# A change to a kernel

A Trainium2 kernel in raw Bass. Each change is traced through the code before it is run; then its result is given, and at the end why.

## The inputs

From the reference program:

~~~python
D_MODEL = 1024
BATCH = 1
SEQ = 256
DEPTH = 2
GRID_W = 64
CTX_LEN = 256
HEAD_DIM = 64
EPS = 1e-6
NEG = -1e30
FOURIER_WIDTH = D_MODEL // 2
FOURIER_GROUPS = 4
FOURIER_GROUP_CH = FOURIER_WIDTH // FOURIER_GROUPS
WIN_Q_HEADS = (D_MODEL // 2) // HEAD_DIM
WIN_KV_HEADS = 2
WIN_RADIUS = 128
WIN_BLOCK = 128
EV_IN_WIDTH = FOURIER_WIDTH + (WIN_Q_HEADS + 2 * WIN_KV_HEADS) * HEAD_DIM
EV_OUT_WIDTH = FOURIER_WIDTH + WIN_Q_HEADS * HEAD_DIM
NA_HEADS = D_MODEL // HEAD_DIM
NA_KH = 8
NA_KW = 16
ROPE_THETA = 10000.0
ROPE_FREQS = HEAD_DIM // 4
D_FF = ((8 * D_MODEL // 3 + 255) // 256) * 256
N_EVEN = (DEPTH + 1) // 2
N_ODD = DEPTH // 2
DEPTH_2 = 1
N_META = 16
D_HY = 512
HY_GROUPS = 8
HY_SHORT = 3
HY_EMB = 33
HY_BANDS = (HY_EMB - 1) // 2
HY_FFN = 64
HY_TARGET = 1e-2
HY_DECAY_HI = 0.3
HY_DECAY_LO = 1.5
D_RG = 1024
RG_HEADS = 8
RG_HEAD_DIM = D_RG // RG_HEADS
RG_CONV = 4
RG_C = 8.0
PEER_HEADS = 8
N_KEYS = 128
N_EXPERTS = N_KEYS * N_KEYS
D_KEY = 256
def setup_inputs(seed=0):
    out = dict(first_inputs(seed))
    for name, value in second_inputs(seed + 1).items():
        if name != "x":
            out[name + "_2"] = value
    return out
def setup_inputs(seed=0):
    import zlib
    import numpy as np
    out = dict(_drawn_inputs(seed))
    spreads = {}
    factors = {'norm1_g': 5.924,
     'norm2_g': 3.662,
     'ev_q_norm': 8.0,
     'ev_k_norm': 8.0,
     'ev_sink': 8.0,
     'od_q_norm': 8.0,
     'od_k_norm': 8.0,
     'od_rel_bias': 8.0,
     'g_final_2': 24.985,
     'b_gate_2': 54.832,
     'hy_freq_2': 37.477,
     'rg_gate_b_2': 200.0,
     'g_ffn_2': 200.0,
     'meta_2': 8.0,
     'g_mix_2': 8.0,
     'hy_conv_b_2': 8.0,
     'hy_w1_2': 2.699,
     'hy_b1_2': 2.699,
     'hy_w2_2': 2.814,
     'hy_b2_2': 3.702,
     'hy_w3_2': 2.704,
     'hy_b3_2': 3.581,
     'rg_conv_b_2': 64.0,
     'rg_gate_w_2': 18.192,
     'rg_lambda_2': 60.672}
    for name, (base, spread) in spreads.items():
        noise = np.random.default_rng([zlib.crc32(name.encode()), seed]).standard_normal(out[name].shape)
        drawn = base * np.exp(spread * noise) if base else spread * noise
        out[name] = __import__('jax').numpy.asarray(drawn.astype(out[name].dtype))
    for name, factor in factors.items():
        out[name] = (out[name] * factor).astype(out[name].dtype)
    return out
~~~

## The kernel

This version passes the check below. Parts that the changes do not touch are left out, as marked.

~~~python
from contextlib import ExitStack
import numpy as np
import concourse.bass as bass
from concourse import mybir
F32 = mybir.dt.float32
F32R = mybir.dt.float32r
U32 = mybir.dt.uint32
ALU = mybir.AluOpType
ACT = mybir.ActivationFunctionType
AX = mybir.AxisListType.X
P = 128
D = 1024
DC = D // P
L = 256
C = 256
T = L + C
QT = L // P
FF = 2816
FC = FF // P
# ... lines 20 to 23 left out
LT = META + L
# ... lines 25 to 31 left out
KEYS = 128
PH = 8
TOPK = 16
RING = 6
PARTS = 3
# ... lines 37 to 39 left out
STREAM = [("ada0a", 16), ("ev_in", 10), ("ada0b", 32), ("ada1a", 16), ("ev_out", 8), ("ffn_gu0", 2 * FC), ("ffn_d0", FC),
          ("od_in", 24), ("ada1b", 32), ("od_out", 8), ("ffn_gu1", 2 * FC), ("ffn_d1", FC),
          ("w_in2a", 16), ("rg_gate0", 2), ("w_in2b", 12), ("rg_gate1", 2), ("w_in2c", 16), ("rg_out", 8),
          ("hy_out", 4), ("w_out2", 8), ("wq", 16), ("peer", 2 * KEYS)]
SLOT = {}
_at = 0
for _n, _c in STREAM:
# ... lines 47 to 52 stand in the diff
TILE = {}
_at = 0
for _n, _c in TILES:
    TILE[_n] = _at
    _at += _c
# ... lines 58 to 62 left out
for _n, _c in PARAMS:
# ... lines 64 to 67 left out
H0 = 4096
P0 = 8192
SQ0 = 20480
R0 = 26624
# ... lines 72 to 74 left out
COS0 = 40960
SIN0 = 41472
MASKO0 = 41984
SMALL0 = 42496
# ... lines 79 to 111 left out
TAIL0 = 32768
# ... lines 113 to 115 left out
for _n, _c in SMALLS:
# ... lines 117 to 126 left out
NSMALL = SP0 + 96 - SMALL0
ATT = [dict(pairs=4, qt=4), dict(pairs=8, qt=2)]
UNITS = 32
# ... lines 130 to 142 stand in the diff
        bank = [ctx.enter_context(nc.psum_tensor(f"bank{i}", [P, 512], F32)) for i in range(8)]
        def sem(name):
            return ctx.enter_context(nc.semaphore(name))
        def view(at, *dims, parts=P):
            n = int(np.prod(dims))
            if at >= SMALL0:
                v = small_zone[0:parts, at - SMALL0:at - SMALL0 + n]
            elif at >= TAIL0:
                assert at + n <= SMALL0
                v = tail_zone[0:parts, at - TAIL0:at - TAIL0 + n]
            else:
                assert at + n <= TAIL0
                v = main_zone[0:parts, at:at + n]
            if len(dims) == 2:
                return v.rearrange("p (a b) -> p a b", a=dims[0])
            if len(dims) == 3:
                return v.rearrange("p (a b c) -> p a b c", a=dims[0], b=dims[1])
            if len(dims) == 4:
                return v.rearrange("p (a b c d) -> p a b c d", a=dims[0], b=dims[1], c=dims[2])
            return v
        def small(name):
            return view(SMALL0 + SM[name], dict(SMALLS)[name])
        def par(name, i, parts=P):
            return view(PAR0 + PAR[name] + i, 1, parts=parts)
        ident, ones, block64, perm, iota = (small(n) for n in ("ident", "ones", "block", "perm", "iota"))
        landed = [sem(f"weights_landed{r}") for r in range(RING)]
        blocks_used = sem("weight_blocks_used")
        params_in = sem("params_in")
        x_in = sem("x_in")
        even_in = sem("even_tables_in")
        bias_in = sem("bias_in")
        hyena_in = sem("hyena_tables_in")
        meta_in = sem("meta_tokens_in")
# ... lines 176 to 184 left out
        scaled_ready = sem("scaled_ready")
        normed = sem("normed")
        x_ready = sem("x_ready")
        tile_ready = sem("tile_ready")
        tile_free = sem("tile_free")
# ... lines 190 to 198 left out
        qk_normed = sem("qk_normed")
        rot_ready = sem("rotated_ready")
        rot_read = sem("rotated_read")
        cos_ready = sem("cos_part_ready")
# ... lines 203 to 210 left out
        rsum_ready = sem("rsum_reciprocal_ready")
        probs_ready = sem("probs_ready")
# ... lines 213 to 215 left out
        o_copied = sem("attention_out_copied")
# ... lines 217 to 252 left out
        oh1 = sem("first_one_hot_ready")
        oh2 = sem("second_one_hot_ready")
# ... lines 255 to 260 stand in the diff
        parts_begun = sem("expert_blocks_begun")
        w_hi = sem("weight_high_parts")
        w_lo = sem("weight_low_parts")
# ... lines 264 to 274 left out
        out_done = sem("out_done")
        X = view(X0, DC, T)
# ... lines 277 to 284 stand in the diff
        silu_c = view(CS_0, DC, 2)
        PR = view(PR0, 44, LT)
        norms = [
            dict(src=X, n=T, out=H, sq=view(SQ0, DC, T), layer=0, which=0),
            dict(src=X, n=T, out=H, sq=view(SQ0, DC, T), layer=0, which=1),
            dict(src=X, n=T, out=H, sq=view(SQ0, DC, T), layer=1, which=0),
            dict(src=X[:, :, 0:L], n=L, out=H[:, :, 0:L], sq=view(SQ0, DC, L), layer=1, which=1),
# ... lines 292 to 294 left out
        def halves(n):
            return [(0, L, 0), (L, T, 1)][:n // L]
        projections = [view(P0, 10, T), view(P0, 24, T)]
# ... lines 298 to 300 left out
        att_e = view(SQ0 + 1040, 2, 520)
        att_pt = view(SQ0 + 2080, 2, 4, P)
        mask_e = view(MASKE0, 4, T)
        bias = view(BIAS0, QT, 16, L)
        mask_o = view(MASKO0, QT, L)
        stat = view(ST0, 4, 2 * UNITS)
# ... lines 307 to 318 left out
        def evacuated(eng, name, count):
            eng.wait_ge(tile_free, TILE[name] + count)
# ... lines 321 to 353 stand in the diff
            sp.wait_ge(out_done, 16 * QT)
        @block.tensor
        def _(pe):
            def weights(s, i=None):
                v = 16 * (s // RING + 1)
                pe.wait_ge(landed[s % RING], v if i is None else i * 16 + v)
                return ring[:, (s % RING) * 1024:(s % RING + 1) * 1024].rearrange("p (k m) -> p k m", k=8)
            def bank_of(n, i=None):
                if n >= LB:
                    pe.wait_ge(tile_free, n - LB + 1 if i is None else i * RING + (n - LB + 1))
                return bank[n % LB]
            def project(name, count, rhs, w, start=0, until=None):
                s0, n0 = SLOT[name], TILE[name]
                def tile(j, i=None):
                    wb = weights(s0 + j, i)
                    o = bank_of(n0 + j, i)
                    for k in range(DC):
                        mm = pe.matmul(o[:, 0:w], wb[:, k, :], rhs[:, k, :], start=(k == 0), stop=(k == DC - 1))
                        if k == 0:
                            mm.then_inc(blocks_used, 1)
                    mm.then_inc(tile_ready, 1)
                if start or until:
                    for j in range(start, until or count):
                        tile(j)
                    return
                rounds = count // RING
                if rounds >= 2:
                    with pe.Fori(0, rounds) as i:
                        for j in range(RING):
                            tile(j, i)
                    rest = range(rounds * RING, count)
                else:
                    rest = range(count)
                for j in rest:
                    tile(j)
            def packed(name, tiles, chunks, rhs, w):
                for m in range(tiles):
                    o = bank_of(TILE[name] + m)
                    for k in range(chunks):
                        b = m * chunks + k
                        if b % 8 == 0:
                            wb = weights(SLOT[name] + b // 8)
                        mm = pe.matmul(o[:, 0:w], wb[:, b % 8, :], rhs(m, k), start=(k == 0), stop=(k == chunks - 1))
                        if b % 8 == 0:
                            mm.then_inc(blocks_used, 1)
                    mm.then_inc(tile_ready, 1)
            def ada(name, j, col, signal=False):
                wb = weights(SLOT[name] + j)
# ... lines 402 to 463 left out
            def v_turn(l):
                pr = projections[l]
                c0, n, done = [(9, 1, 0), (16, 8, 1)][l]
# ... lines 467 to 473 left out
            def attention(l):
# ... lines 475 to 489 left out
                def turn(i):
                    pe.wait_ge(probs_ready, u0 + i + 1)
# ... lines 492 to 497 left out
                def values(i):
                    pair, qt, half = us[i]
                    pe.wait_ge(pt_copied, u0 + i + 1)
                    if i >= 2:
                        pe.wait_ge(o_copied, u0 + i - 1)
# ... lines 503 to 506 left out
                for i in range(UNITS + 3):
                    if i < UNITS:
                        scores(i)
                        n = len(fill[l])
                        for f in fill[l][i * n // UNITS:(i + 1) * n // UNITS]:
                            ada(*f)
                    if 0 <= i - 2 < UNITS:
                        turn(i - 2)
# ... lines 515 to 526 stand in the diff
                ada("ada0a", j, 2 * j, j == 15)
            norm(0)
            pe.wait_ge(normed, 1)
            project("ev_in", 10, H, T)
# ... lines 531 to 539 left out
            pe.wait_ge(normed, 3)
# ... lines 541 to 550 left out
            pe.wait_ge(normed, 5)
# ... lines 552 to 559 left out
            def rg_gates(d):
                pe.wait_ge(xc_ready, d + 1)
                name = f"rg_gate{d}"
                for m in range(16):
                    o = bank_of(TILE[name] + m)
                    if m % 8 == 0:
                        wb = weights(SLOT[name] + m // 8)
# ... lines 567 to 573 left out
            def dft(n):
                kind, f = n // 3, n % 3
                src = [ut, ut, ks[:, 0], ks[:, 1]][kind]
# ... lines 577 to 678 left out
            gate_tokens()
            with pe.Fori(1, L // 16) as i:
# ... lines 681 to 690 stand in the diff
                                       start=(k == 0 and n == 0), stop=(k == DC - 1 and n == 2))
                        if k == 0 and n == 0:
                            mm.then_inc(parts_begun, 1)
# ... lines 694 to 704 stand in the diff
                mm.then_inc(acc_ready if last else ev_used, 1)
            up(0, 0)
# ... lines 707 to 709 left out
            with pe.Fori(1, KEYS // 3) as i:
# ... lines 711 to 718 left out
        def _(act):
            links = [0]
            def link(ins):
                links[0] += 1
                ins.then_inc(act_chain, 1)
                act.wait_ge(act_chain, links[0])
            def norm(k):
# ... lines 726 to 728 left out
                elif k == 4:
                    act.wait_ge(x_ready, 1)
                    act.wait_ge(meta_in, 16)
                else:
                    evacuated(act, ["ev_out", "ffn_d0", "od_out", "", "w_out2"][k - 1], DC)
# ... lines 734 to 740 stand in the diff
                            shift = MOD[:, d["layer"], 24 * d["which"] + c, s:s + 1]
                            last = act.activation(d["out"][:, c, a:b], d["out"][:, c, a:b], ACT.Identity, bias=shift)
                    last.then_inc(normed, 1)
            def tile(name, j):
                act.wait_ge(tile_ready, TILE[name] + j + 1)
                return bank[(TILE[name] + j) % LB]
# ... lines 747 to 754 left out
            def v_copy(l):
                act.wait_ge(qk_ready, l + 1)
                n, done = [(1, 0), (8, 1)][l]
                for j in range(n):
                    act.wait_ge(vt_ready, done + j + 1)
                    act.activation(V[l][:, :, j, :], bank[2 + (done + j) % 2][:, :].rearrange("p (k n) -> p k n", k=4),
                                   ACT.Copy).then_inc(vt_copied, 1)
            def attention(l):
                u0 = l * UNITS
                for i in range(UNITS + 2):
                    if i < UNITS:
                        act.wait_ge(rowmax_ready, u0 + i + 1)
                        if i >= 2:
                            act.wait_ge(pt_ready, u0 + i - 1)
                        act.activation(att_e[:, i % 2, 0:T + 1], att_s[:, i % 2, 0:T + 1], ACT.Exp,
                                       bias=stat[:, 1, u0 + i:u0 + i + 1],
                                       accum_out=stat[:, 2, u0 + i:u0 + i + 1]).then_inc(exp_ready, 1)
                    j = i - 2
                    if 0 <= j < UNITS:
                        act.wait_ge(pt_ready, u0 + j + 1)
                        if j >= 2:
# ... lines 776 to 787 stand in the diff
            for j in range(10):
                b = tile("ev_in", j)
                last = act.activation(projections[0][:, j, :], b[:, :], ACT.Copy)
                last.then_inc(tile_free, 1)
            for u in range(9):
                if u < 8:
# ... lines 794 to 796 left out
                    act.activation(view(SQ0 + 4096 + 512 * (u % 2), 512), bank[4 + u % 2][:, :], ACT.Copy).then_inc(f1_copied, 1)
                if u >= 1:
                    v = u - 1
                    act.wait_ge(f2_ready, v + 1)
                    act.activation(H[:, v // 2, (v % 2) * L:(v % 2 + 1) * L], bank[6 + v % 2][:, 0:L], ACT.Copy).then_inc(f2_copied, 1)
            qk_norm(0)
# ... lines 803 to 809 stand in the diff
                last = act.activation(projections[1][:, j, :], b[:, :], ACT.Copy)
                last.then_inc(tile_free, 1)
            qk_norm(1)
# ... lines 813 to 819 stand in the diff
            ut, uf, kf = view(UT0, 3, HY), view(UF0, 2, 3, HY), view(KF0, 2, 3, HY)
            def split2(a, b):
                for j in range(a, b):
                    name, first = [("w_in2a", 0), ("w_in2b", 16), ("w_in2c", 28)][(j >= 16) + (j >= 28)]
                    p = tile(name, j - first)[:, 0:LT]
# ... lines 825 to 832 left out
                    last.then_inc(tile_free, 1)
            def gate_tiles(d):
                if d == 1:
                    act.wait_ge(scanned, 1)
                for m in range(16):
                    p = tile(f"rg_gate{d}", m)[:, 0:LT]
                    act.activation([RG, IG][m // 8][:, m % 8, :], p, ACT.Sigmoid,
                                   bias=par("rgb", 16 * d + m)).then_inc(tile_free, 1)
# ... lines 841 to 856 left out
            sp = view(SP0, 6, 16)
# ... lines 858 to 878 left out
            for m in range(DC):
                p = tile("rg_out", m)
                act.activation(MG[:, m, :], p[:, 0:L], ACT.Copy).then_inc(tile_free, 1)
            for tt in range(3):
                act.wait_ge(ut_ready, tt + 1)
                act.activation(ut[0:TTW[tt], tt, :], bank[6 + tt % 2][0:TTW[tt], :], ACT.Copy).then_inc(ut_copied, 1)
# ... lines 885 to 888 left out
            act.wait_ge(normed, 6)
            for j in range(16):
                b = tile("wq", j)
                last = act.activation(q[:, j, :], b[:, 0:L], ACT.Copy)
                last.then_inc(tile_free, 1)
            s = view(S0, 8, 512)
            for n in range(8):
                act.wait_ge(ks_ready, n + 1)
                act.activation(s[:, n, :], bank[4 + n % 2][:, :], ACT.Copy).then_inc(ks_copied, 1)
# ... lines 898 to 900 left out
            for n, at in enumerate((E1T0, E2T0, GT0)):
                act.wait_ge(picks_t, n + 1)
                act.activation(view(at, L), bank[4 + n][:, 0:L], ACT.Copy).then_inc(picks_copied, 1)
            gates = view(0, KEYS, L)
            act.wait_ge(n2_split, 1)
            with act.Fori(0, L // 16) as i:
                for g in range(4):
                    act.wait_ge(gate_psum, i * 4 + (g + 1))
                    act.activation(gates[:, :, bass.ds(i * 16 + 4 * g, 4)].rearrange("p e t -> p t e"),
# ... lines 910 to 945 stand in the diff
                act.wait_ge(ysq_ready, n + 1)
            act.wait_ge(yvar_ready, 1)
            act.activation(stat[:, 1, 0:QT], stat[:, 1, 0:QT], ACT.Sqrt).then_inc(ystd_ready, 1)
        @block.vector
        def _(dve):
            links = [0]
            def link(ins):
                links[0] += 1
                ins.then_inc(dve_chain, 1)
                dve.wait_ge(dve_chain, links[0])
# ... lines 956 to 959 left out
            def stt(o, a, s, b, op0, op1):
                return dve.scalar_tensor_tensor(out=o, in0=a, scalar=s, in1=b, op0=op0, op1=op1)
            def tt_(o, a, b, op):
                return dve.tensor_tensor(o, a, b, op)
            def mods(l, which):
                a, b = [(0, 16), (16, 48)][which]
                dve.wait_ge(ada_ready, 2 * l + which + 1)
# ... lines 967 to 972 left out
            def norm(k):
# ... lines 974 to 976 left out
                ts(rstd[:, 0:n], bank[6][:, 0:n], 1.0 / D, EPS, ALU.mult, ALU.add).then_inc(var_ready, 1)
                dve.wait_ge(std_ready, k + 1)
# ... lines 979 to 990 stand in the diff
            def qk_norm(l):
                base = sum(QKN[:l])
                for j, (c, w, off) in enumerate(qk_chunks(l)):
                    dve.wait_ge(qk_sums, base + j + 1)
                    ts(view(R0 + off, w), bank[4 + (base + j) % 2][:, 0:w], 1.0 / HD, EPS, ALU.mult, ALU.add).then_inc(qk_sums_read, 1)
# ... lines 996 to 1004 left out
                last.then_inc(qk_normed, 1)
# ... lines 1006 to 1010 left out
                dve.wait_ge(cos_ready, 1)
                tt_(projections[0][:, 4:9, :], view(R0, 5, T), view(SQ0, 5, T), ALU.add).then_inc(qk_ready, 1)
            def attention(l):
                u0 = l * UNITS
                us = list(units(l))
                if l == 1:
                    dve.wait_ge(exp_ready, UNITS)
                    link(dve.memset(att_s[:, :, T:T + 1], NEG))
                for i in range(UNITS + 3):
                    if i < UNITS:
                        pair, qt, half = us[i]
                        s = att_s[:, i % 2]
                        b = bank[i % 2]
                        dve.wait_ge(scores_ready, u0 + i + 1)
                        if i >= 2:
                            dve.wait_ge(exp_ready, u0 + i - 1)
                        if l == 0:
                            dve.tensor_copy(s[:, T:T + 1], par("sink", pair + 4 * half))
                            last = stt(s[:, 0:T], b[:, 0:T], HD ** -0.5, mask_e[:, qt, :], ALU.mult, ALU.add)
                        else:
                            if i == 0:
                                dve.wait_ge(bias_masked, 1)
                            ts(s[:, L:T], b[:, L:T], HD ** -0.5, None, ALU.mult)
                            last = stt(s[:, 0:L], b[:, 0:L], HD ** -0.5, bias[:, qt, 2 * pair + half, :], ALU.mult, ALU.add)
                        last.then_inc(scores_read, 1)
                        dve.wait_ge(scores_read, u0 + i + 1)
                        u = u0 + i
                        link(dve.tensor_reduce(stat[:, 0, u:u + 1], s[:, 0:T + 1], AX, ALU.max))
                        ts(stat[:, 1, u:u + 1], stat[:, 0, u:u + 1], -1.0, None, ALU.mult).then_inc(rowmax_ready, 1)
                    j = i - 1
                    if 0 <= j < UNITS:
                        dve.wait_ge(exp_ready, u0 + j + 1)
                        dve.reciprocal(stat[:, 3, u0 + j:u0 + j + 1], stat[:, 2, u0 + j:u0 + j + 1]).then_inc(rsum_ready, 1)
                    j = i - 3
                    if 0 <= j < UNITS:
                        pair, qt, half = us[j]
                        h = slice(64 * half, 64 * half + 64)
                        dve.wait_ge(o_ready, u0 + j + 1)
                        dve.tensor_copy(H[h, MIXC[l] + pair, qt * P:(qt + 1) * P], bank[4 + j % 2][h, 0:P]).then_inc(o_copied, 1)
            def residual(name, l, chunk, w):
                for m in range(DC):
                    b = tile(name, m)
# ... lines 1053 to 1064 stand in the diff
            qk_norm(0)
            attention(0)
            mods(0, 1)
# ... lines 1068 to 1083 stand in the diff
            sp = view(SP0, 6, 16)
            lam = view(PAR0 + PAR["rlam"], 16)
            link(ts(sp[:, 0, :], lam, -1.0, None, ALU.mult))
            tt_(sp[:, 0, :], sp[:, 0, :], lam, ALU.min).then_inc(lam_neg, 1)
            dve.wait_ge(lam_exp, 1)
            link(ts(sp[:, 2, :], sp[:, 1, :], 2.0, None, ALU.add))
# ... lines 1090 to 1124 left out
            def rg_scan(d):
                dve.wait_ge(mult_ready, d + 1)
                first = slice(0, 1) if d == 0 else slice(LT - 1, LT)
# ... lines 1128 to 1273 left out
            tt_(GV, GV, GS.unsqueeze(2).broadcast_to([P, NP, TOPK]), ALU.mult).then_inc(picks_ready, 1)
            link(dve.tensor_copy(n2p[:, 0], N2))
            tt_(n2p[:, 1], N2, n2p[:, 0].bitcast(F32), ALU.subtract).then_inc(n2_split, 1)
# ... lines 1277 to 1280 left out
            def rows(i=None):
                def col(v, j, n=1):
                    return v[:, j:j + n] if i is None else v[:, bass.ds(i * 16 + j, n)]
                for g in range(2):
                    if i is not None:
                        dve.wait_ge(gate_psum, i * 4 + (2 * g - 2))
                    tt_(one2[:, 8 * g:8 * g + OWN2, :], col(e2, 8 * g, OWN2).unsqueeze(2).broadcast_to([P, OWN2, P]),
                        iota.unsqueeze(1).broadcast_to([P, OWN2, P]), ALU.is_equal).then_inc(oh2, 1)
# ... lines 1289 to 1291 left out
            with dve.Fori(1, L // 16) as i:
                rows(i)
# ... lines 1294 to 1304 stand in the diff
                g = gates[:, e, :] if i is None else gates[:, bass.ds(i * 3 + e, 1), :].rearrange("p a t -> p (a t)")
                tt_(p, p, g, ALU.mult).then_inc(a_full, 1)
                dve.wait_ge(a_full, e + 1 if i is None else i * 3 + (e + 1))
                if i is not None:
                    dve.wait_ge(ev_used, i * 3 + (e - 2))
                elif e >= 3:
                    dve.wait_ge(ev_used, e - 2)
# ... lines 1312 to 1333 stand in the diff
            dve.wait_ge(ystd_ready, 1)
            link(dve.reciprocal(stat[:, 1, 0:QT], stat[:, 1, 0:QT]))
# ... lines 1336 to 1342 left out
        def _(pool):
            pool.dma_start(view(SMALL0, NSM), t["smalls"][:, :]).then_inc(params_in, 16)
            pool.dma_start(view(PAR0, NPAR), t["params"][:, :]).then_inc(params_in, 16)
            pool.dma_start(X[:, :, 0:L], t["xT"].rearrange("(c p) n -> p c n", p=P)).then_inc(x_in, 16)
            pool.dma_start(X[:, :, L:T], t["ctxT"].rearrange("(c p) n -> p c n", p=P)).then_inc(x_in, 16)
            pool.dma_start(view(DFTE0, 1280), t["dft_even"][:, :]).then_inc(even_in, 16)
# ... lines 1349 to 1354 stand in the diff
                    r0 = 3 - (2 * qt + qr)
                    pool.dma_start(bias[64 * qr:64 * qr + 64, qt, :, :],
                                   t["rel_bias"][:, :, r0 * 64:(r0 + 4) * 64].rearrange("h q k -> q h k")).then_inc(bias_in, 16)
            pool.wait_ge(bias_in, 16 * 5)
            for qt in range(QT):
# ... lines 1360 to 1375 stand in the diff
            pool.wait_ge(x_ready, 1)
            pool.dma_start(view(FCOS0, 3 * FQ), t["dft_cos"][:, :]).then_inc(hyena_in, 16)
            pool.dma_start(view(FSIN0, 3 * FQ), t["dft_sin"][:, :]).then_inc(hyena_in, 16)
            pool.dma_start(view(ICOS0, 3 * LT), t["idft_cos"][:, :]).then_inc(hyena_in, 16)
            pool.dma_start(view(ISIN0, 3 * LT), t["idft_sin"][:, :]).then_inc(hyena_in, 16)
            pool.dma_start(view(KF0, 2 * 3 * HY), t["decay"][:, :]).then_inc(hyena_in, 16)
            pool.dma_start(view(FILT0, LT, parts=EMB), t["hyena_z"][:, :]).then_inc(hyena_in, 16)
            pool.dma_start(view(FILT0 + LT, HF, parts=EMB), t["hy_w1"][:, :]).then_inc(hyena_in, 16)
            pool.dma_start(view(FILT0 + LT + HF, HF, parts=HF), t["hy_w2"][:, :]).then_inc(hyena_in, 16)
            pool.dma_start(view(FILT0 + LT + 2 * HF, 2 * HY, parts=HF + 1), t["hy_w3"][:, :]).then_inc(hyena_in, 16)
            pool.wait_ge(hyena_done, 1)
            pool.dma_start(view(KEYT0, 16 * KEYS), t["keysT"][:, :]).then_inc(keys_in, 16)
# ... lines 1388 to 1468 left out
    return dict(smalls=smalls, rope_cos=cos, rope_sin=sin, dft_even=dft_even, mask_even=mask_even,
                mask_odd=np.ascontiguousarray(mask_odd), dft_cos=rows(np.cos(a), FQ), dft_sin=rows(np.sin(a), FQ),
                idft_cos=rows(((np.cos(a) * wf) / N).T, LT), idft_sin=rows(((np.sin(a) * wf) / N).T, LT),
                decay=np.concatenate([rows(dec, HY), rows(decb, HY)], 1), hyena_z=z.T.astype(f))
# ... lines 1473 to 1479 left out
def layout(x):
# ... lines 1481 to 1486 left out
    parts = {
# ... lines 1488 to 1503 left out
    stream = np.empty((NSLOTS, P, 1024), np.float32)
    for name, count in STREAM:
# ... lines 1506 to 1531 left out
    return dict(
        stream=stream, params=params, xT=x["x"][0].T, ctxT=x["ctx"][0].T, metaT=x["meta_2"].T, rel_bias=rb,
# ... lines 1534 to 1552 left out
~~~

## The check

Each version is built for the chip and then run in the instruction-level simulator with its race detector on. The run must end, and the outputs must be finite and agree with the reference within bounds. A version can fail by a data race, a semaphore race, a deadlock, NaN or inf, wrong values, a read of memory that it has not written, or a refusal by the build. The simulator fills memory that was never written with NaN and refuses most reads of bytes that still belong to an earlier tile.

## Change 1, to the kernel above

~~~diff
--- before.py
+++ after.py
@@ -47,6 +47,16 @@
     SLOT[_n] = _at
     _at += _c
 NSLOTS = _at
+SPLIT = ("ffn_gu0", "ffn_d0", "ffn_gu1", "ffn_d1", "peer")
+ORD = {}
+KIND = []
+_n = [0, 0]
+for _name, _c in STREAM:
+    _k = _name in SPLIT
+    ORD[_name] = _n[_k]
+    for _i in range(_c):
+        KIND.append((_k, _n[_k], _name, _i))
+        _n[_k] += 1
 TILES = [("ev_in", 10), ("ev_out", 8), ("ffn_gu0", 2 * FC), ("ffn_d0", 8), ("od_in", 24), ("od_out", 8),
          ("ffn_gu1", 2 * FC), ("ffn_d1", 8), ("w_in2a", 16), ("rg_gate0", 16), ("w_in2b", 12),
          ("rg_gate1", 16), ("w_in2c", 16), ("rg_out", 8), ("hy_out", 8), ("w_out2", 8), ("wq", 16)]
@@ -130,13 +140,22 @@
 def build(nc, t, out):
     with ExitStack() as ctx:
         small_zone = ctx.enter_context(nc.sbuf_tensor("small_zone", [P, NSMALL], F32))
-        main_zone = ctx.enter_context(nc.sbuf_tensor("main_zone", [P, TAIL0], F32))
         ring = ctx.enter_context(nc.sbuf_tensor("weight_ring", [P, RING * 1024], F32))
-        with nc.sbuf_tensor("tail_zone", [P, SMALL0 - TAIL0], F32) as tail_zone:
-            pass
+        with nc.sbuf_tensor("main_zone", [P, TAIL0], F32) as main_zone:
+            with nc.sbuf_tensor("tail_zone", [P, SMALL0 - TAIL0], F32) as tail_zone:
+                pass
+        with nc.sbuf_tensor("residual_place", [P, H0], F32):
+            with nc.sbuf_tensor("ffn_in_parts", [P, 2 * DC * T], F32R) as ffn_in_parts:
+                with nc.sbuf_tensor("ffn_hidden_parts", [P, 2 * FC * T], F32R) as ffn_hidden_parts:
+                    with nc.sbuf_tensor("ffn_w_parts", [P, PARTS * 2 * 1024], F32R) as ffn_w_parts:
+                        pass
+        ctx.enter_context(nc.sbuf_tensor("gates_place", [P, TAIL0], F32))
         n2_parts = ctx.enter_context(nc.sbuf_tensor("n2_parts", [P, 2 * DC * L], F32R))
         w_parts = ctx.enter_context(nc.sbuf_tensor("w_parts", [P, PARTS * 2 * 1024], F32R))
         a_parts = ctx.enter_context(nc.sbuf_tensor("a_parts", [P, 3 * 2 * L], F32R))
+        fin = ffn_in_parts[:, :].rearrange("p (h c n) -> p h c n", h=2, c=DC)
+        fhid = ffn_hidden_parts[:, :].rearrange("p (h c n) -> p h c n", h=2, c=FC)
+        fwp = ffn_w_parts[:, :].rearrange("p (r h n) -> p r h n", r=PARTS, h=2)
         n2p = n2_parts[:, :].rearrange("p (h c n) -> p h c n", h=2, c=DC)
         wp = w_parts[:, :].rearrange("p (r h n) -> p r h n", r=PARTS, h=2)
         ap_ = a_parts[:, :].rearrange("p (r h n) -> p r h n", r=3, h=2)
@@ -255,6 +274,7 @@
         e2_staged = sem("second_keys_staged")
         gate_psum = sem("expert_gates_summed")
         gate_copied = sem("expert_gates_copied")
+        fin_hi = sem("ffn_input_high_parts")
         seeded = sem("residual_in_sum")
         oh2_pool = sem("second_one_hot_of_gpsimd")
         n2_split = sem("expert_input_split")
@@ -277,8 +297,9 @@
         H = view(H0, DC, T)
         HR = view(HR0, DC, LT)
         N2 = view(N20, DC, L)
-        hidden = view(P0, FC, T)
-        gate_act = view(SQ0, 2, T)
+        ffn_raw = view(24576, DC, T)
+        gate_act = view(COS0, 2, T)
+        TERMS = ((0, 0), (0, 1), (1, 0))
         rstd = view(RS0, T)
         MOD = view(MOD0, 2, 48, 2)
         GA = view(GA0, 2, 2, DC, 2)
@@ -321,33 +342,35 @@
         block = ctx.enter_context(nc.Block())
         @block.sync
         def _(sp):
-            def load(s, i=None):
-                src = t["stream"][s, :, :] if i is None else t["stream"][bass.ds(i * RING + s, 1), :, :].rearrange("a p n -> p (a n)")
-                sp.dma_start(ring[:, (s % RING) * 1024:(s % RING + 1) * 1024], src).then_inc(landed[s % RING], 16)
+            def load(s):
+                sp.dma_start(ring[:, (s % RING) * 1024:(s % RING + 1) * 1024], t["stream"][s, :, :]).then_inc(landed[s % RING], 16)
             for s in range(RING):
                 load(s)
-            first = SLOT["peer"]
-            rounds = first // RING
-            with sp.Fori(1, rounds) as i:
-                for s in range(RING):
-                    sp.wait_ge(blocks_used, i * RING + (s + 2 - RING))
-                    load(s, i)
-            for s in range(rounds * RING, first + RING):
-                if s < first + RING - 1:
-                    sp.wait_ge(blocks_used, s + 2 - RING)
-                else:
-                    evacuated(sp, "wq", 16)
-                load(s)
-            count = 2 * KEYS - RING
-            with sp.Fori(0, count // RING) as i:
-                for j in range(RING):
-                    sp.wait_ge(w_lo, i * RING + (j + 1))
-                    s = first + RING + j
-                    src = t["stream"][bass.ds(i * RING + s, 1), :, :].rearrange("a p n -> p (a n)")
-                    sp.dma_start(ring[:, (s % RING) * 1024:(s % RING + 1) * 1024], src).then_inc(landed[s % RING], 16)
-            for j in range(count // RING * RING, count):
-                sp.wait_ge(w_lo, j + 1)
-                load(first + RING + j)
+            def release(s):
+                split, n, name, i = KIND[s - RING]
+                if split:
+                    return w_lo, n + 1
+                if KIND[s - RING + 1][0]:
+                    return tile_free, TILE[name] + dict(TILES)[name]
+                return blocks_used, n + 2
+            s = RING
+            while s < NSLOTS:
+                sem_, v = release(s)
+                run = 1
+                while s + run < NSLOTS and release(s + run) == (sem_, v + run):
+                    run += 1
+                if run < 2 * RING:
+                    sp.wait_ge(sem_, v)
+                    load(s)
+                    s += 1
+                    continue
+                with sp.Fori(0, run // RING) as i:
+                    for j in range(RING):
+                        sp.wait_ge(sem_, i * RING + (v + j))
+                        src = t["stream"][bass.ds(i * RING + (s + j), 1), :, :].rearrange("a p n -> p (a n)")
+                        r = (s + j) % RING
+                        sp.dma_start(ring[:, r * 1024:(r + 1) * 1024], src).then_inc(landed[r], 16)
+                s += run // RING * RING
             for tt in range(QT):
                 sp.wait_ge(out_ready, tt + 1)
                 sp.dma_start(out[0, tt * P:(tt + 1) * P, :], view(Y0 + tt * D, D)).then_inc(out_done, 16)
@@ -515,12 +538,43 @@
                     if 0 <= i - 3 < UNITS:
                         values(i - 3)
                 pe.wait_ge(o_copied, u0 + UNITS)
+            def split_block(n, i=None):
+                pe.wait_ge(w_lo, n + 1 if i is None else i * RING + (n + 1))
+                return fwp[:, n % PARTS].rearrange("p h (k m) -> p h k m", k=DC)
             def gate_up(l, w):
                 pe.wait_ge(normed, 2 * l + 2)
-                project(f"ffn_gu{l}", 2 * FC, H[:, :, 0:w], w)
+                name = f"ffn_gu{l}"
+                def tile(j, i=None):
+                    wb = split_block(ORD[name] + j, i)
+                    o = bank_of(TILE[name] + j, i)
+                    for k in range(DC):
+                        for n, (hw, hx) in enumerate(TERMS):
+                            mm = pe.matmul(o[:, 0:w], wb[:, hw, k, :], fin[:, hx, k, 0:w],
+                                           start=(k == 0 and n == 0), stop=(k == DC - 1 and n == 2))
+                            if k == 0 and n == 0:
+                                mm.then_inc(parts_begun, 1)
+                    mm.then_inc(tile_ready, 1)
+                rounds = 2 * FC // RING
+                with pe.Fori(0, rounds) as i:
+                    for j in range(RING):
+                        tile(j, i)
+                for j in range(rounds * RING, 2 * FC):
+                    tile(j)
             def down(l, w):
                 evacuated(pe, f"ffn_gu{l}", 2 * FC)
-                packed(f"ffn_d{l}", DC, FC, lambda m, k: hidden[:, k, 0:w], w)
+                name = f"ffn_d{l}"
+                for m in range(DC):
+                    o = bank_of(TILE[name] + m)
+                    for k in range(FC):
+                        b = m * FC + k
+                        if b % 8 == 0:
+                            wb = split_block(ORD[name] + b // 8)
+                        for n, (hw, hx) in enumerate(TERMS):
+                            mm = pe.matmul(o[:, 0:w], wb[:, hw, b % 8, :], fhid[:, hx, k, 0:w],
+                                           start=(k == 0 and n == 0), stop=(k == FC - 1 and n == 2))
+                            if b % 8 == 0 and n == 0:
+                                mm.then_inc(parts_begun, 1)
+                    mm.then_inc(tile_ready, 1)
             pe.wait_ge(params_in, 32)
             pe.wait_ge(cond_ready, 1)
             for j in range(16):
@@ -681,10 +735,10 @@
                 gate_tokens(i)
             pe.wait_ge(gate_copied, L // 4)
             pe.wait_ge(n2_split, 1)
-            TERMS = ((0, 0), (0, 1), (1, 0))
+            B = ORD["peer"]
             def up(e, b, i=None):
-                pe.wait_ge(w_lo, b + 1 if i is None else i * RING + (b + 1))
-                w = wp[:, b % PARTS].rearrange("p h (k m) -> p h k m", k=DC)
+                pe.wait_ge(w_lo, B + b + 1 if i is None else i * RING + (B + b + 1))
+                w = wp[:, (B + b) % PARTS].rearrange("p h (k m) -> p h k m", k=DC)
                 for k in range(DC):
                     for n, (hw, hx) in enumerate(TERMS):
                         mm = pe.matmul(bank[e % 3][:, 0:L], w[:, hw, k, :], n2p[:, hx, k, :],
@@ -694,11 +748,11 @@
                 mm.then_inc(eu_ready, 1)
             def spread(e, b, i=None, last=False):
                 pe.wait_ge(ea_ready, e + 1 if i is None else i * 3 + (e + 1))
-                pe.wait_ge(w_lo, b + 1 if i is None else i * RING + (b + 1))
+                pe.wait_ge(w_lo, B + b + 1 if i is None else i * RING + (B + b + 1))
                 for n in range(4):
                     for m, (ha, hw) in enumerate(TERMS):
                         mm = pe.matmul(acc[n][:, :], ap_[:, e % 3, ha, (n // 2) * P:(n // 2 + 1) * P],
-                                       wp[:, b % PARTS, hw, (n % 2) * 512:(n % 2 + 1) * 512], start=False,
+                                       wp[:, (B + b) % PARTS, hw, (n % 2) * 512:(n % 2 + 1) * 512], start=False,
                                        stop=(last and m == 2), skip_group_check=True)
                         if n == 0 and m == 0:
                             mm.then_inc(parts_begun, 1)
@@ -734,7 +788,14 @@
                 act.activation(d["sq"], d["src"], ACT.Square).then_inc(squares_ready, 1)
                 act.wait_ge(var_ready, k + 1)
                 act.activation(rstd[:, 0:d["n"]], rstd[:, 0:d["n"]], ACT.Sqrt).then_inc(std_ready, 1)
-                if k < 4:
+                if k in (1, 3):
+                    act.wait_ge(scaled_ready, k + 1)
+                    for c in range(DC):
+                        for a, b, s in halves(d["n"]):
+                            last = act.activation(fin[:, 0, c, a:b], ffn_raw[:, c, a:b], ACT.Identity,
+                                                  bias=MOD[:, d["layer"], 24 + c, s:s + 1])
+                    last.then_inc(fin_hi, 1)
+                elif k < 4:
                     act.wait_ge(scaled_ready, k + 1)
                     for c in range(DC):
                         for a, b, s in halves(d["n"]):
@@ -776,12 +837,29 @@
                             act.wait_ge(o_ready, u0 + j - 1)
                         act.activation(att_pt[:, j % 2], bank[2 + j % 2][:, :].rearrange("p (k n) -> p k n", k=4),
                                        ACT.Copy).then_inc(pt_copied, 1)
-            def silu(l, w):
+            def high(name, b, i=None, parts=None):
+                s, n = SLOT[name] + b, ORD[name] + b
+                v = 16 * (s // RING + 1)
+                act.wait_ge(landed[s % RING], v if i is None else i * 16 + v)
+                if n >= PARTS:
+                    act.wait_ge(parts_begun, n - PARTS + 2 if i is None else i * RING + (n - PARTS + 2))
+                parts = fwp if parts is None else parts
+                act.activation(parts[:, n % PARTS, 0, :], ring[:, (s % RING) * 1024:(s % RING + 1) * 1024],
+                               ACT.Copy).then_inc(w_hi, 1)
+            def ffn(l, w):
+                name = f"ffn_gu{l}"
+                for b in range(PARTS):
+                    high(name, b)
                 for m in range(FC):
-                    b = tile(f"ffn_gu{l}", 2 * m)
+                    b = tile(name, 2 * m)
                     if m >= 2:
-                        evacuated(act, f"ffn_gu{l}", 2 * (m - 1))
+                        evacuated(act, name, 2 * (m - 1))
                     act.activation(gate_act[:, m % 2, 0:w], b[:, 0:w], ACT.Silu).then_inc(silu_ready, 1)
+                    for b in (2 * m + 3, 2 * m + 4):
+                        if b < 2 * FC:
+                            high(name, b)
+                for b in range(FC):
+                    high(f"ffn_d{l}", b)
             act.wait_ge(params_in, 32)
             act.activation(silu_c, view(PAR0 + PAR["c"], DC, 2), ACT.Silu).then_inc(cond_ready, 1)
             norm(0)
@@ -803,7 +881,7 @@
             v_copy(0)
             attention(0)
             norm(1)
-            silu(0, T)
+            ffn(0, T)
             norm(2)
             for j in range(24):
                 b = tile("od_in", j)
@@ -813,7 +891,7 @@
             v_copy(1)
             attention(1)
             norm(3)
-            silu(1, L)
+            ffn(1, L)
             norm(4)
             XC, RG, IG, TG = (view(a, RC, LT) for a in (XC0, RG0, IG0, TG0))
             hid = view(HID0, 4, LT)
@@ -910,36 +988,26 @@
                                    bank[g][:, :].rearrange("p (t e) -> p t e", t=4), ACT.Copy).then_inc(gate_copied, 1)
             act.wait_ge(gate_copied, L // 4)
             s0 = SLOT["peer"]
-            def high(b, i=None):
-                s = s0 + b
-                v = 16 * (s // RING + 1)
-                act.wait_ge(landed[s % RING], v if i is None else i * 16 + v)
-                if b >= PARTS:
-                    act.wait_ge(parts_begun, b - PARTS + 2 if i is None else i * RING + (b - PARTS + 2))
-                elif i is not None:
-                    act.wait_ge(parts_begun, i * RING + (b - PARTS + 2))
-                act.activation(wp[:, b % PARTS, 0, :], ring[:, (s % RING) * 1024:(s % RING + 1) * 1024],
-                               ACT.Copy).then_inc(w_hi, 1)
             def gelu(e, i=None):
                 act.wait_ge(eu_ready, e + 1 if i is None else i * 3 + (e + 1))
                 b = bank[e % 3][:, 0:L]
                 act.activation(b, b, ACT.Gelu_apprx_tanh).then_inc(gelu_ready, 1)
-            high(0)
+            high("peer", 0, None, wp)
             for e in range(3):
-                high(2 * e + 1)
+                high("peer", 2 * e + 1, None, wp)
                 gelu(e)
-                high(2 * e + 2)
+                high("peer", 2 * e + 2, None, wp)
             with act.Fori(1, KEYS // 3) as i:
                 for e in range(3):
-                    high(2 * e + 1, i)
+                    high("peer", 2 * e + 1, i, wp)
                     gelu(e, i)
-                    high(2 * e + 2, i)
+                    high("peer", 2 * e + 2, i, wp)
             e = KEYS // 3 * 3
-            high(2 * e + 1)
+            high("peer", 2 * e + 1, None, wp)
             gelu(e)
-            high(2 * e + 2)
+            high("peer", 2 * e + 2, None, wp)
             gelu(e + 1)
-            high(2 * KEYS - 1)
+            high("peer", 2 * KEYS - 1, None, wp)
             act.wait_ge(acc_ready, 1)
             for n in range(4):
                 act.activation(view(FS0, 512), bank[4 + n][:, :], ACT.Square, accum_out=stat[:, 0, n:n + 1]).then_inc(ysq_ready, 1)
@@ -979,12 +1047,20 @@
                 link(dve.reciprocal(rstd[:, 0:n], rstd[:, 0:n]))
                 for c in range(DC):
                     if k < 4:
+                        o = ffn_raw if k in (1, 3) else d["out"]
                         for a, b, s in halves(n):
-                            last = stt(d["out"][:, c, a:b], d["src"][:, c, a:b], GA[:, d["layer"], d["which"], c, s:s + 1],
+                            last = stt(o[:, c, a:b], d["src"][:, c, a:b], GA[:, d["layer"], d["which"], c, s:s + 1],
                                        rstd[:, a:b], ALU.mult, ALU.mult)
                     else:
                         last = stt(d["out"][:, c, :], d["src"][:, c, :], par(d["gain"], c), rstd[:, 0:n], ALU.mult, ALU.mult)
                 last.then_inc(scaled_ready if k < 4 else normed, 1)
+                if k in (1, 3):
+                    dve.wait_ge(fin_hi, k // 2 + 1)
+                    for c in range(DC):
+                        for a, b, s in halves(n):
+                            last = stt(fin[:, 1, c, a:b], ffn_raw[:, c, a:b], MOD[:, d["layer"], 24 + c, s:s + 1],
+                                       fin[:, 0, c, a:b].bitcast(F32), ALU.add, ALU.subtract)
+                    last.then_inc(normed, 1)
             def tile(name, j):
                 dve.wait_ge(tile_ready, TILE[name] + j + 1)
                 return bank[(TILE[name] + j) % LB]
@@ -1053,12 +1129,36 @@
                     for a, e, s in halves(w):
                         last = stt(X[:, m, a:e], b[:, a:e], MOD[:, l, chunk + m, s:s + 1], X[:, m, a:e], ALU.mult, ALU.add)
                     last.then_inc(tile_free, 1)
-            def hidden_mul(l, w):
+            def low(name, b, i=None, parts=None):
+                s, n = SLOT[name] + b, ORD[name] + b
+                dve.wait_ge(w_hi, n + 1 if i is None else i * RING + (n + 1))
+                parts = fwp if parts is None else parts
+                tt_(parts[:, n % PARTS, 1, :], ring[:, (s % RING) * 1024:(s % RING + 1) * 1024],
+                    parts[:, n % PARTS, 0, :].bitcast(F32), ALU.subtract).then_inc(w_lo, 1)
+            def ffn(l, w):
+                name = f"ffn_gu{l}"
+                for b in range(PARTS):
+                    low(name, b)
                 for m in range(FC):
-                    b = tile(f"ffn_gu{l}", 2 * m + 1)
+                    if 2 * m + 3 < 2 * FC:
+                        low(name, 2 * m + 3)
+                    p = tile(name, 2 * m + 1)[:, 0:w]
                     dve.wait_ge(silu_ready, l * FC + m + 1)
-                    last = tt_(hidden[:, m, 0:w], gate_act[:, m % 2, 0:w], b[:, 0:w], ALU.mult)
-                    last.then_inc(tile_free, 2)
+                    link(tt_(p, gate_act[:, m % 2, 0:w], p, ALU.mult))
+                    link(dve.tensor_copy(fhid[:, 0, m, 0:w], p))
+                    tt_(fhid[:, 1, m, 0:w], p, fhid[:, 0, m, 0:w].bitcast(F32), ALU.subtract).then_inc(tile_free, 2)
+                    if 2 * m + 4 < 2 * FC:
+                        low(name, 2 * m + 4)
+                name, done = f"ffn_d{l}", 0
+                for m in range(DC):
+                    until = min(FC, (FC * (m + 1) - 1) // 8 + 3)
+                    for b in range(done, until):
+                        low(name, b)
+                    done = until
+                    b = tile(name, m)
+                    for a, e, s in halves(w):
+                        last = stt(X[:, m, a:e], b[:, a:e], MOD[:, l, 40 + m, s:s + 1], X[:, m, a:e], ALU.mult, ALU.add)
+                    last.then_inc(tile_free, 1)
             dve.wait_ge(params_in, 32)
             mods(0, 0)
             norm(0)
@@ -1068,16 +1168,14 @@
             mods(1, 0)
             residual("ev_out", 0, 16, T)
             norm(1)
-            hidden_mul(0, T)
-            residual("ffn_d0", 0, 40, T)
+            ffn(0, T)
             norm(2)
             qk_norm(1)
             attention(1)
             mods(1, 1)
             residual("od_out", 1, 16, L)
             norm(3)
-            hidden_mul(1, L)
-            residual("ffn_d1", 1, 40, L)
+            ffn(1, L)
             evacuated(dve, "ffn_d1", DC)
             dve.tensor_copy(HR[:, :, META:LT], X[:, :, 0:L]).then_inc(x_ready, 1)
             norm(4)
@@ -1294,11 +1392,6 @@
             gates = view(0, KEYS, L)
             dve.wait_ge(gate_copied, L // 4)
             s0 = SLOT["peer"]
-            def low(b, i=None):
-                s = s0 + b
-                dve.wait_ge(w_hi, b + 1 if i is None else i * RING + (b + 1))
-                tt_(wp[:, b % PARTS, 1, :], ring[:, (s % RING) * 1024:(s % RING + 1) * 1024],
-                    wp[:, b % PARTS, 0, :].bitcast(F32), ALU.subtract).then_inc(w_lo, 1)
             def activate(e, i=None):
                 p = bank[e % 3][:, 0:L]
                 dve.wait_ge(gelu_ready, e + 1 if i is None else i * 3 + (e + 1))
@@ -1312,22 +1405,22 @@
                 dve.tensor_copy(ap_[:, e % 3, 0, :], p).then_inc(a_hi, 1)
                 dve.wait_ge(a_hi, e + 1 if i is None else i * 3 + (e + 1))
                 tt_(ap_[:, e % 3, 1, :], p, ap_[:, e % 3, 0, :].bitcast(F32), ALU.subtract).then_inc(ea_ready, 1)
-            low(0)
+            low("peer", 0, None, wp)
             for e in range(3):
-                low(2 * e + 1)
+                low("peer", 2 * e + 1, None, wp)
                 activate(e)
-                low(2 * e + 2)
+                low("peer", 2 * e + 2, None, wp)
             with dve.Fori(1, KEYS // 3) as i:
                 for e in range(3):
-                    low(2 * e + 1, i)
+                    low("peer", 2 * e + 1, i, wp)
                     activate(e, i)
-                    low(2 * e + 2, i)
+                    low("peer", 2 * e + 2, i, wp)
             e = KEYS // 3 * 3
-            low(2 * e + 1)
+            low("peer", 2 * e + 1, None, wp)
             activate(e)
-            low(2 * e + 2)
+            low("peer", 2 * e + 2, None, wp)
             activate(e + 1)
-            low(2 * KEYS - 1)
+            low("peer", 2 * KEYS - 1, None, wp)
             dve.wait_ge(ysq_ready, 4)
             link(tt_(stat[:, 1, 0:QT], stat[:, 0, 0:4:2], stat[:, 0, 1:4:2], ALU.add))
             ts(stat[:, 1, 0:QT], stat[:, 1, 0:QT], 1.0 / D, EPS, ALU.mult, ALU.add).then_inc(yvar_ready, 1)
@@ -1349,6 +1442,17 @@
             pool.dma_start(view(MASKE0, 4 * T), t["mask_even"][:, :]).then_inc(even_in, 16)
             pool.dma_start(view(COS0, T), t["rope_cos"][:, :]).then_inc(even_in, 16)
             pool.dma_start(view(SIN0, T), t["rope_sin"][:, :]).then_inc(even_in, 16)
+            pool.wait_ge(even_in, 16 * 4)
+            pool.wait_ge(qk_normed, 1)
+            pool.tensor_tensor(view(R0, 5, T), projections[0][:, 4:9, :],
+                               view(COS0, T).unsqueeze(1).broadcast_to([P, 5, T]), ALU.mult).then_inc(cos_ready, 1)
+            def attention(l):
+                for i in range(UNITS):
+                    pool.wait_ge(rsum_ready, l * UNITS + i + 1)
+                    e = att_e[:, i % 2, 0:T]
+                    pool.tensor_scalar(e, e, stat[:, 3, l * UNITS + i:l * UNITS + i + 1], None, ALU.mult).then_inc(probs_ready, 1)
+            attention(0)
+            evacuated(pool, "ffn_d0", DC)
             pool.dma_start(view(MASKO0, QT * L), t["mask_odd"][:, :]).then_inc(bias_in, 16)
             for qt in range(QT):
                 for qr in range(2):
@@ -1360,16 +1464,6 @@
                 last = pool.tensor_tensor(bias[:, qt], bias[:, qt],
                                           mask_o[:, qt, :].unsqueeze(1).broadcast_to([P, 16, L]), ALU.add)
             last.then_inc(bias_masked, 1)
-            pool.wait_ge(even_in, 16 * 4)
-            pool.wait_ge(qk_normed, 1)
-            pool.tensor_tensor(view(R0, 5, T), projections[0][:, 4:9, :],
-                               view(COS0, T).unsqueeze(1).broadcast_to([P, 5, T]), ALU.mult).then_inc(cos_ready, 1)
-            def attention(l):
-                for i in range(UNITS):
-                    pool.wait_ge(rsum_ready, l * UNITS + i + 1)
-                    e = att_e[:, i % 2, 0:T]
-                    pool.tensor_scalar(e, e, stat[:, 3, l * UNITS + i:l * UNITS + i + 1], None, ALU.mult).then_inc(probs_ready, 1)
-            attention(0)
             attention(1)
             pool.wait_ge(o_copied, 2 * UNITS)
             pool.dma_start(HR[:, :, 0:META], t["metaT"].rearrange("(c p) n -> p c n", p=P)).then_inc(meta_in, 16)
~~~

### Trace

1. The hunks, in order.
 - Tables `SPLIT`, `ORD`, `KIND` number split and plain blocks separately.
 - SBUF: `main_zone` becomes scoped like `tail_zone`; `ffn_in_parts`, `ffn_hidden_parts`, `ffn_w_parts` overlay them, and `gates_place` reserves the main span.
 - New semaphore `fin_hi`; `ffn_raw` at 24576; `gate_act` moves to COS0.
 - sp: loader rewritten with `release`.
 - PE: `split_block`, `gate_up`, `down` use three terms; `up`/`spread` shift by B.
 - ACT: norm 1/3 writes `fin`; `high` is generalised; `ffn`.
 - DVE: norm 1/3 low part; `low`; `ffn` replaces `hidden_mul` and the down residual.
 - Pool: mask, bias and cos order moved; wait on `ffn_d0`.

2. Space, in floats per partition. Small and ring come first (ring 6144). Overlay A is main 32768 plus tail 9728 = 42496. Overlay B is H0 4096 + 2·8·512 = 8192 + 2·22·512 = 22528 + 3·2·1024 = 6144, ending at 40960. Overlay C is 32768 + n2_parts 4096 + w_parts 6144 + a_parts 1536 = 44544. Offsets from the main base: fin 4096–12288, fhid 12288–34816, fwp 34816–40960. COS0 = 40960 lies just past fwp, and `gate_act` 2·512 fills 40960–41984, that is COS and SIN. MASKO0 = 41984 is clear. The total is NSMALL + 6144 + 44544. C is unchanged in size and its members existed before, so growth is nil. The tail overlay previously ended at the same place. Space closes.

3. ORD. Split blocks: gu0 44 at 0, d0 22 at 44, gu1 44 at 66, d1 22 at 110, peer 256 at 132. B = 132, and 132 % 3 = 0. Stream: ada0a 16, ev_in 26, ada0b 58, ada1a 74, ev_out 82, so ffn_gu0 is slots 82–125, d0 126–147, od_in 148–171, ada1b 172–203, od_out 204–211, gu1 212–255, d1 256–277, w_in2a 278 onward, then 16+2+12+2+16+8+4+8+16 = 84, so peer = 362. NSLOTS = 618.

4. Loader. Slot s waits for block s−6. For a plain block n the value is `blocks_used, n + 2`: the next block's first matmul has completed, so the former's reads finished, since MATMULs complete in program order. If the next is split, its release is `tile_free` for the last plain tile: block 81 (ev_out's last) is released by ev_out evacuated; block 211 likewise od_out; block 361 by wq, 16. Before each split section the named plain item has a TILES entry. For d0's end, a split block followed by plain returns `w_lo, n+1`, which is right, as ACT and DVE are a split block's only readers in the ring and DVE low n follows high n. Plain n across a split section: last plain before is ev_out 81 (ordinal 81); od_in first is ordinal 82. blocks_used counts only plain starts, if `ada` increments once per block, in lines left out but unaltered. Consistent.
 Runs: first waits from s = 6: blocks_used 2,3,… up to ordinal 80: 82 blocks minus the last, so blocks 0–80, run 81, 13 rounds = 78; then 3 singles, then the tile_free. In the loop, slot uses `i * RING + (s + j)` and wait `i*RING + v + j`. Correct. The tile_free entry then w_lo 1.. for s−6 = 82–147, run 66 = 11 rounds. A run could merge tile_free with the next only if sem equal; no.

5. Does load order make a deadlock? Loads are sequential on sp, so each release must come without needing a later load. Slot 87 (gu0 block 5) needs ev_out evacuated; that needs no slot past 81. Slots 88.. need w_lo. Slot 148 (od_in 0) needs block 142 low, i.e. d0 block 16. These are all consumers running ahead. Fine.

6. `high` gating: n ≥ 3 waits `parts_begun` ≥ n−1, i.e. block n−2 begun, so block n−3's reads done. At n = 44 (d0 block 0): parts_begun 43, block 42 begun. First gu1 block 66: parts_begun 65, i.e. block 64 begun, so 63 done. Peer block 132 writes `w_parts`, wait 131: met. Peer in the loop: i = 1 gives v + 16, and n − 1 + 6. Six per i, B = 132 adds. `parts_begun` per peer block is one in both up and spread. Good. ring index (s % RING) with s0 = 362 uses v = 16*(s//6+1) + 16 i: one landing per slot per round. Good.

7. ACT/DVE/PE interlock in ffn gate-up. ACT: high 0,1,2; then m = 0: tile 0, wait tile_ready; silu; high 3 (needs parts_begun 2, block 1 begun), high 4 (needs block 2 begun). PE block 2 needs low 2, done at the start, and bank_of for LB banks. DVE: low 0–2, m = 0: low 3 (w_hi 4), tile 1, silu, multiply, low 4. PE tile 1 does not need low 3. Middle m = 10: ACT waits tile 20, evacuated 18; high 23 needs block 21 begun, whose low 21 = 2·9+3 was DVE's at m = 9 before its tile 19. high 24 needs block 22 begun: low 22 = 2·9+4, DVE after m = 9's product. Neither depends on ACT's later work. Bank freeing: block 22 needs bank of tile 22−LB; LB is not printed. The product at m frees two tiles; tiles through 19 are freed once m = 9 finishes. If LB ≥ 3, tile 22 needs 20 freed: DVE finishes m = 9 giving tile_free 20. LB = 3 suffices. `norms` and the old code used bank 6 for sums; LB is likely at least 3.
 Last m = 21: high 45, 46 skipped; then `high("ffn_d", 0)` n = 44 needs block 42 begun.

8. Down. DVE m = 0: until = min(22, 21//8 + 3 = 5): low 0–4. PE tile 0 uses blocks 0–2. ACT high d3 needs block d1 begun, needing low d1: available. low 4 needs high 4, needing d2 begun: PE has it after lows 0–2. Good. m = 1: until = 43//8+3 = 8, low 5–7; high 7 needs d5 begun; tile 1 uses blocks 22//8 = 2 to 5. To begin d5 PE needs tile 1's bank and the lows through d5: fine. Good. m = 3: 87//8+3 = 13: high 12 needs d10 begun, tile 3 uses 8.25–10. m = 7: 22. No cycle. Block 2's tail at tile 0/1 shared: b = 22 is inside block 2, `wb` persists. Reuse of fwp for d5 waits d3 begun, right.

9. Bank write `tt_(p, gate_act, p)` in PSUM: one PSUM input, fp32, legal. `fhid[:,0]` copy rounds to F32R. `link` orders them. ACT silu m reads tile 2m while DVE works on tile 2m−1; different banks. gate_act slot m%2 reuse: ACT waits evacuated 2(m−1), i.e. product m−2 done. Good.

10. Overlay lifetimes.
 - fin at 4096–12288 covers H (4096–8192) and P0 onward. Norm 1's ACT writes fin[:,0] at 4096–8192 and DVE fin[:,1] at 8192–12288, projections. H was read by ev_out's matmuls, finished since norm waits on residuals. For norm 3, projections[1] is P0 8192–20480: attention is over.
 - `ffn_raw` 24576–28672 lies inside fhid; reads by fin parts precede normed, then PE matmuls. fhid is written after tile_ready. Closed. But sq at 20480–24576 is also fhid: read by PE for norm sums before. rstd RS0 is in an unprinted place, presumably small.
 - fwp at 34816–40960 is written by ACT after norm 1. Which objects live there? R0 26624 + …, DFTE0, BIAS0, MASKE0 are unprinted. Bias needs 2·16·256 = 8192, so it overlaps; Pool's moved DMA therefore waits `ffn_d0` evacuated. In layer 1, `high` of gu1 begins after norm 3, bias read by attention(1) over.

11. Is ffn_raw in R0's span (26624 on), qk rotation data? Read before attention. Pool's write of R0 at cos and DVE's read of it precede qk_ready. Fine. In layer 1 does bias's place survive norm 2 and qk_norm(1), as before? Same addresses after the delay; norm 2's sq is 20480–24576.

12. Pool order: previously bias DMAs were early, now after attention(0) and `ffn_d0`. `wait bias_in 16*5` counts one mask and four bias loads. Attention(1) on DVE waits bias_masked before unit 0; Pool gives it before its attention(1). The DVE wait needs no Pool probs first. No deadlock. The mask_even tables wait `even_in 64`: four DMAs, dft_even, mask, cos, sin. COS is read by Pool at cos; SIN by whom? A left-out line in qk_norm(0), and it precedes qk_ready. gate_act overwriting SIN comes after attention(0).

13.  The remaining question for Pool is the neighbour after attention(1): `pool.wait_ge(o_copied, 2 * UNITS)` then `pool.dma_start(HR[:, :, 0:META], ...).then_inc(meta_in, 16)`. It waits for attention 1 only, not for ffn(1). HR = view(HR0, DC, LT). HR0's line is left out, but LT − L = META = 16 by the token layout (LT = 272 fits TTW's three tiles), so HR takes 8·272 = 2176 floats.

14. Where can HR lie? It is copied from X by `dve.tensor_copy(HR[:, :, META:LT], X[:, :, 0:L])`, so it is not in X (0–4096). During ffn(1), fin, fhid and fwp span 4096–40960, and gate_act 40960–41984; only 512 floats remain below SMALL0. In the small zone: B and C leave 212992 − 4·(6144 + 44544) = 10240 bytes, 2560 floats, of the roughly 208 KiB the Trainium skill calls usable on trn2. ident, ones, block, perm, iota, rstd 512, MOD 192, GA 64, stat 256 and SP 96 already pass 1100 without the parameters, so 2176 more does not fit. HR must overlap an FFN buffer.

15. Do bytes really meet? With w = 256, fin and fhid use columns 0–255 of each 512-wide chunk; the HR meta pieces are 16 floats at strides of 272, residues 0, 272, 32, 304, 64, 336, 96, 368 from HR0, so some land in a used half for any base. fwp is used whole. Formerly `hidden` ended at 8192 + 11264 = 19456 and left room above, which explains the early DMA. What orders this DMA against `high`, `fin` or `fhid` writes? ACT's `meta_in` wait stands in norm(4), after ffn(1). Nothing earlier.

16. Weighing. Arithmetic, loader counts and interlocks hold. The meta-token DMA is unordered with layer 1's new FFN writes, and the FFN would also overwrite the tokens before norm(4) reads them. The detector should report the race before the values are compared. The unseen HR0 is the residual doubt.

Verdict before the run: it fails with a data race (chance of passing: 25 in 100).

### Result

The version failed with a data race.

~~~text
RaceCondition: Single-core race (core 0)
WRITE(ffn_w_parts) without proper synchronization with prior op WRITE(tail_zone) that updates meta_tokens_in to 16, but this WRITE only waited on meta_tokens_in >= 0. The prior op is SDMA packets on SWDGE queue 0 (qPoolDynamic) engines 0,1,2,3,4,5,6,7,8,9,10,11,12,13,14,15 (#13 on engine 0).
Prior Instruction I-10320 :  PL DMACopy wait:S[attention_out_copied]>=64 out=[dt.float32@tail_zone_set+7552:[[9728, 128], [272, 8], [1, 16]]] in=[dt.float32@in_metaT_set:[[16, 128], [2048, 8], [1, 16]]] queue=qPoolDynamic mode=Copy oob_is_err=True cce_op=AluOpType.bypass single_packet=False ant_dge_precooked=False  update:S[meta_tokens_in]+=16
Current Instruction I-8753 : DVE TensorTensor wait:S[weight_high_parts]>=69 out=[dt.float32r@ffn_w_parts_set+5120:[[6144, 128], [1, 1024]]] in=[dt.float32@weight_ring_set+4096:[[6144, 128], [1, 1024]], dt.float32@ffn_w_parts_set+4096:[[6144, 128], [1, 1024]]] op=AluOpType.subtract  update:S[weight_low_parts]++1
~~~

## Trying a fix

Steps 13 to 15 found this. `tail_zone+7552` puts HR0 at 40320; the DVE write at `ffn_w_parts+5120` (gu1 block 2, `w_hi` 69) covers 39936 to 40960. A repair must hold the `meta_in` DMA, still gated by `o_copied` 64, until `ffn_d1` is evacuated.

~~~diff
--- before.py
+++ after.py
@@ -1466,5 +1466,5 @@
             last.then_inc(bias_masked, 1)
             attention(1)
-            pool.wait_ge(o_copied, 2 * UNITS)
+            evacuated(pool, "ffn_d1", DC)
             pool.dma_start(HR[:, :, 0:META], t["metaT"].rearrange("(c p) n -> p c n", p=P)).then_inc(meta_in, 16)
             pool.wait_ge(x_ready, 1)
~~~

The last `ffn_d1` evacuation by DVE follows every low part, every product reading `gate_act` and all attention copies, so it covers the old wait too. ACT first needs `meta_in` in norm(4), and later `tile_free` increments follow that, so neither a deadlock nor a semaphore race is expected. No space or count changes. The remaining risk is a fault after layer 1, such as the shifted expert counts, which the trace found consistent. Chance of passing: 84 in 100.

The patched version passed the check.

The pass confirms that the meta-token DMA was the fault and that the expert counts hold in the simulator; the patched version was not run on a chip. The patch cures the fault: the wait ends after the last access of the FFN buffers. It gives up the overlap of that DMA with `od_out` and `ffn(1)`. The printed lines show no second prefetch to mend.

## Why change 1 failed

The rule is the code's own: a DMA's write and another engine's write to shared bytes need a semaphore between them. In the passing kernel the place kept them apart, since `gate_act` also stood at SQ0, clear of `HR`. On a chip, tokens landing early are overwritten by weight parts and silu values, and tokens landing while the parts or `gate_act` are in use can corrupt them (not run).

The trace in hindsight. The trace's forecast was right. Steps 13 to 16 decided it and hold: the DMA waits "for attention 1 only" while the FFN now covers the tail. HR0 is left out, and step 14 placed `HR` by elimination, counting `rstd`, `MOD` and others in the small zone, where of these the printed lines show only the five constants and the 96 floats at `SP0`. Those five, if 128 floats each, leave 1920 of 2560, still under 2176, so the conclusion stands. Step 15's residues concern `fin` and `fhid`; the reported collision is in `ffn_w_parts`, which the same step calls used whole. By the offsets, two of the later token pieces, at 41136 and 41680, also meet the columns of `gate_act` that layer 1 uses. BIAS0 in step 10 and LB in step 7 were guesses from left-out lines. The pass of the patched version supports the interlocks of steps 4 to 9 in the simulator.

To carry over. When new buffers are overlaid on a shared zone, list every DMA that writes into that zone. For each, check that its wait covers the new buffers' accesses to those bytes before it, as well as those of any old tenant, and that the last use of its data is ordered before their next write to those bytes.
